# A change to a kernel

A Trainium2 kernel in raw Bass. Each change is traced through the code before it is run; then its result is given, and at the end why.

## The inputs

From the reference program:

~~~python
D_MODEL = 1024
BATCH = 1
SEQ = 128
DEPTH = 2
DEC_BATCH = 1
DEC_SEQ = 256
PAST_LEN = 128
GRID_W = 64
GDN_HEADS = 4
GDN_DK = 128
GDN_DV = 128
GDN_W = GDN_HEADS * GDN_DV
SHORT_CONV = 5
GDN_CHUNK = 64
GLA_HEADS = 4
GLA_DK = 64
GLA_DV = 128
GLA_KW = GLA_HEADS * GLA_DK
GLA_VW = GLA_HEADS * GLA_DV
GLA_RANK = 16
GLA_TAU = 16.0
GLA_CHUNK = 64
DIFF_HEADS = 4
DIFF_DH = 64
DIFF_VD = 2 * DIFF_DH
DIFF_QW = DIFF_HEADS * 2 * DIFF_DH
DIFF_VW = DIFF_HEADS * DIFF_VD
Q_BLOCK = 128
ROPE_THETA = 10000.0
MIX_W = 512
N_BRANCH = 3
N_EXPERTS = 16
N_GROUPS = 4
GROUP_SIZE = N_EXPERTS // N_GROUPS
TOP_K = 2
D_FF = 512
ALPHA = (2 * DEPTH) ** 0.25
BETA_INIT = (8 * DEPTH) ** -0.25
EPS = 1e-6
IN_SIZES = (3 * GDN_W, GDN_W, 2 * GDN_HEADS, 2 * GDN_HEADS,
            GLA_KW, GLA_KW, GLA_VW, GLA_VW, 2 * GLA_RANK,
            DIFF_QW, DIFF_QW, DIFF_VW, N_BRANCH * D_MODEL)
IN_SPLITS = tuple(sum(IN_SIZES[:i + 1]) for i in range(len(IN_SIZES) - 1))
D_IN = sum(IN_SIZES)
~~~

The reference program's inputs, by name, type and shape:

~~~text
x_prompt: float32 [1, 128, 1024]
x_sample: float32 [1, 256, 1024]
c: float32 [1, 1024]
state_gdn: float32 [1, 2, 2, 4, 128, 128]
state_gla: float32 [1, 2, 2, 4, 64, 128]
cache_k: float32 [1, 2, 128, 4, 128]
cache_v: float32 [1, 2, 128, 4, 128]
c_ctx: float32 [1024]
w_mod: float32 [2, 1024, 6144]
b_mod: float32 [2, 6144]
w_in: float32 [2, 1024, 8240]
gdn_conv: float32 [2, 5, 1536]
gdn_a_log: float32 [2, 2, 4]
gdn_dt_bias: float32 [2, 2, 4]
gdn_norm: float32 [2, 128]
gla_w_gate: float32 [2, 2, 16, 256]
gla_b_gate: float32 [2, 2, 256]
gla_norm: float32 [2, 128]
diff_lambda: float32 [2, 4, 64]
diff_norm: float32 [2, 128]
w_branch: float32 [2, 3, 512, 1024]
w_out: float32 [2, 1024, 1024]
ln_g: float32 [2, 2, 1024]
ln_b: float32 [2, 2, 1024]
router_w: float32 [1024, 16]
router_b: float32 [16]
exp_w_gate: float32 [2, 16, 1024, 512]
exp_w_up: float32 [2, 16, 1024, 512]
exp_w_down: float32 [2, 16, 512, 1024]
~~~

## The kernel

This version passes the check below. Parts that the changes do not touch are left out, as marked.

~~~python
from contextlib import ExitStack
import concourse.bass as bass
import numpy as np
from concourse import mybir
F32 = mybir.dt.float32
U32 = mybir.dt.uint32
ALU = mybir.AluOpType
ACT = mybir.ActivationFunctionType
AX = mybir.AxisListType
P = 128
D = 1024
KC = D // P
DEPTH = 2
SEQ, DEC = 128, 256
T = (SEQ + DEC) // P
TOK = T * P
# ... lines 17 to 25 left out
E = 16
NG = 4
ALPHA = (2 * DEPTH) ** 0.25
# ... lines 29 to 32 left out
CW = TOK + 2
COL = (0, SEQ + 2, SEQ + 2 + P)
IN_COL = dict(qkv=0, z=1536, ba=2048, gqk=2064, gv=2576, r=3088, lr=3600, dq=3632, dk=4144, dv=4656, merge=5168)
RING = 3
SLOTS = 64
MORE = TOK * 2 // SLOTS
JOBS = E + MORE + 2
PAIRS_MAX = (E + MORE) // 2
EP = E + 1
CHUNK_W = KC * W5
PAIRS = ((0, 0), (1, 2), (2, 1))
def lam_init(l):
    return 0.8 - 0.6 * float(np.exp(-0.3 * l))
def constants():
    k, i = np.arange(P)[:, None], np.arange(P)[None, :]
    same = (k // HALF) == (i // HALF)
    mats = dict(ident=k == i, tri0=k <= i, tri1=k >= i, ones=np.ones((P, P)))
    for n in range(LEVELS):
        b = 1 << n
        lower = (k // (2 * b) == i // (2 * b)) & (k // b % 2 == 0) & (i // b % 2 == 1)
        mats[f"level0_{n}"], mats[f"level1_{n}"] = lower, lower.T
    base = i // HALF * HALF
    for d in range(DIR):
        upto = lambda t: same & ((k <= t) if d == 0 else (k >= t))
        ref = base + (HALF // 2 if d == 0 else HALF // 2 - 1)
# ... lines 58 to 67 stand in the diff
    pos = np.arange(DEC)
    inv = np.float32(10000.0) ** (-np.arange(0, 32, 2, dtype=np.float32) / np.float32(32))
    rot = np.zeros((DEC, 2, 2, 2, 16), np.float32)
    for half, where in enumerate((pos // 64, pos % 64)):
        ang = where.astype(np.float32)[:, None] * inv[None, :]
        rot[:, 0, half] = np.cos(ang)[:, None, :]
        rot[:, 1, half, 0], rot[:, 1, half, 1] = -np.sin(ang), np.sin(ang)
    cols["rope"] = rot.reshape(2, P, 128).transpose(1, 0, 2).reshape(P, 256)
    at, where = 0, {}
    for n, m in cols.items():
        where[n] = (at, m.shape[1])
        at += m.shape[1]
    return np.ascontiguousarray(np.concatenate(list(cols.values()), axis=1), np.float32), where
def program(nc, a, consts, y_prompt, y_sample, new_gdn, new_gla, new_k, new_v):
    order, place, dense_end = [], {}, []
    _, cwhere = constants()
    with ExitStack() as ctx:
# ... lines 85 to 87 left out
        def sem(name):
            if name not in sems:
                sems[name] = ctx.enter_context(nc.semaphore(name))
            return sems[name]
        cst = sb("cst", sum(w for _, w in cwhere.values()))
        x = sb("x", T * D)
        xt = sb("xt", KC * TOK)
        ring = sb("ring", RING * CHUNK_W)
        gate = sb("gate", 2 * D)
        modt = sb("modt", DEPTH * 96)
        bcol = sb("bcol", DEPTH * 48)
        crow = sb("crow", P, 16)
        scol = sb("scol", KC * 32)
        mrow = sb("mrow", W5)
        router = sb("router", KC * E)
        rbias = sb("rbias", E)
        wsmall = sb("wsmall", DEPTH * KC * 48)
        convrow = sb("convrow", DEPTH * P, 12 * TAPS)
        convc = sb("convc", 12 * TAPS)
        par = sb("par", DEPTH * 656)
        wgate = sb("wgate", DEPTH * W5, 33)
        lrt = sb("lrt", TOK, 33)
# ... lines 110 to 113 left out
        otok = sb("otok", T * W5)
# ... lines 115 to 123 left out
        banks = [ctx.enter_context(nc.psum_tensor(f"bank{b}", [P, W5], F32)) for b in range(8)]
        bank_full = [sem(f"bank{b}_full") for b in range(8)]
        bank_free = [sem(f"bank{b}_free") for b in range(8)]
        slot_in = [sem(f"slot{s}_in") for s in range(RING)]
        def c(name, a0=None, a1=None):
            at, w = cwhere[name]
            return cst[:, at + (a0 or 0):at + (w if a1 is None else a1)]
        def fan(ap, n):
            return ap.unsqueeze(1).broadcast_to([ap.shape[0], n, ap.shape[-1]])
        def wide(ap, w):
            return ap.unsqueeze(2).broadcast_to([ap.shape[0], ap.shape[1], w])
        xv = x[:, :].rearrange("p (t d) -> p t d", t=T)
        xtv = xt[:, :].rearrange("p (k t) -> p k t", k=KC)
        gatev = gate[:, :].rearrange("p (c d) -> p c d", c=2)
        modv = modt[:, :].rearrange("p (l j c) -> p l j c", l=DEPTH, c=2)
        mod_bank = banks[7]
        qk = qkvp[:, :].rearrange("p (m w) -> p m w", m=12)
        ot = qkvp[:, 0:12 * TOK].rearrange("p (m t) -> p m t", m=12)
# ... lines 142 to 153 left out
        ov = otok[:, :].rearrange("p (t w) -> p t w", t=T)
        ring_in = [ring[:, s * CHUNK_W:(s + 1) * CHUNK_W].rearrange("p (k n) -> p k n", k=KC) for s in range(RING)]
        ring_dn = [ring[:, s * CHUNK_W:(s + 1) * CHUNK_W].rearrange("p (m n) -> p m n", m=4) for s in range(RING)]
        smv = wsmall[:, :].rearrange("p (l k n) -> p l k n", l=DEPTH, k=KC)
        rtv = router[:, :].rearrange("p (k e) -> p k e", k=KC)
# ... lines 159 to 163 left out
        jobs = ctx.enter_context(nc.sbuf_tensor("jobs", [1, 3 * JOBS + 1 + DEPTH], mybir.dt.int32))
        def col(at, n):
            return small[:, at:at + n]
        BETA, GG, GC, TOTC, EGC, ETOT, ETAIL, BEGC = (24 * n for n in range(8))
        AB, EXPA, LAM, LPROD, SS, RS, NM, SUMP, RP, ST, MV, RTR, GSEL, NMR = 192, 216, 224, 228, 360, 376, 392, 396, 400, 228, 428, 440, 1062, 1068
# ... lines 169 to 172 left out
        def take(pe, key):
            b = turn[0] % 7
            turn[0] += 1
            if filled[b]:
                pe.wait_ge(bank_free[b], filled[b])
            filled[b] += 1
            fills[key] = (b, filled[b], 0)
            return banks[b], bank_full[b]
        def full(eng, key, e=None):
            b, n, turn_ = fills[key]
            eng.wait_ge(bank_full[b], n if e is None else e * turn_ + n)
            return banks[b], bank_free[b]
        def drained(eng, key, e=None, back=0):
            b, n, turn_ = fills[key]
            eng.wait_ge(bank_free[b], n - back * turn_ if e is None else e * turn_ + (n - back * turn_))
        def arrived(eng, key, e=None):
            if key not in place:
                place[key] = len(order)
                order.append(key)
            n = place[key]
            first = 16 * (n // RING + 1)
            eng.wait_ge(slot_in[n % RING], first if e is None else e * 32 + first)
            return n % RING
        GD = dict(dt=0, a=1, lt=2, m=3, x=4, xt=5, y=6)
# ... lines 197 to 207 left out
        GL = dict(q_in=3, k_in=4, q_dec=5, k_tail=6)
# ... lines 209 to 229 left out
        EXPERT_BANKS = dict(out=(0, 1), gate=(2,), up=(3,), gather=(4, 5), turned=(6,), back=(7, 0, 1, 2, 3, 4),
# ... lines 231 to 241 left out
        def before_layer(eng, l):
# ... lines 243 to 245 left out
            return eng.value_load(jobs[0:1, BEFORE_AT + l:BEFORE_AT + l + 1], min_val=E // 2, max_val=l * PAIRS_MAX)
        def turns_of(eng, l):
            eng.wait_ge(sem("jobs_listed"), l + 1)
            return eng.value_load(jobs[0:1, TURNS_AT:TURNS_AT + 1], min_val=E // 2 - 1, max_val=PAIRS_MAX - 1)
# ... lines 250 to 258 left out
        chosen = col(RTR + 480, 48)
# ... lines 260 to 262 left out
        def branch_ot(act, l, br):
            for h in range(H):
                ps, free = full(act, ("ot", l, br, h))
                act.activation(ot[:, br * 4 + h, :], ps[:, 0:TOK], ACT.Copy).then_inc(free, 1)
        block = ctx.enter_context(nc.Block())
        def batch(l, p, d):
            return (l * 3 + p) * 2 + d
# ... lines 270 to 276 stand in the diff
            drained(pe, "cond")
            scv = scol[:, :].rearrange("p (k c) -> p k c", k=KC)
            def tokens_product(key, l, w_of, width=W5, scale_key=None):
                for t in range(T):
                    ps, ready = take(pe, (key, l, t))
                    for k in range(KC):
                        mm = pe.matmul(ps[:, 0:width], xtv[:, k, t * P:(t + 1) * P], w_of(k),
                                       start=(k == 0), stop=(k == KC - 1))
                    mm.then_inc(ready, 1)
            def transpose_x(l, which):
                for k in range(KC):
                    ps, ready = take(pe, ("xt", l, which, k))
                    for t in range(T):
                        if k == 0:
# ... lines 291 to 293 left out
                            elif t == 0:
                                pe.wait_ge(sem("x_in"), 32)
                        mm = pe.transpose(ps[:, t * P:(t + 1) * P], xv[:, t, k * P:(k + 1) * P], c("ident"))
                    mm.then_inc(ready, 1)
                drained(pe, ("xt", l, which, KC - 1))
            def finish_branch(l, br):
                pe.wait_ge(sem("branch_normed"), l * 3 + br + 1)
                for h in range(H):
                    ps, ready = take(pe, ("ot", l, br, h))
                    for t in range(T):
                        mm = pe.transpose(ps[:, t * P:(t + 1) * P], ov[:, t, h * P:(h + 1) * P], c("ident"))
                    mm.then_inc(ready, 1)
            def mod_rows(l, j):
                slot = arrived(pe, ("mod", l, j))
                ps, ready = take(pe, ("modrow", l, j))
                for k in range(KC):
                    part = k % 4 * 32
                    mm = pe.matmul(ps[part:part + 32, :], scv[:, k, :], ring_in[slot][:, k, :], start=(k < 4), stop=(k >= 4))
                mm.then_inc(ready, 1)
                chunk_end["mod", l, j] = ("modrow", l, j)
            def mod_columns(l, j):
                drained(pe, ("modrow", l, j))
                if j % 6 == 0 and l * 2 + j // 6:
# ... lines 317 to 325 stand in the diff
                    for cond in range(2):
                        ps, ready = take(pe, ("modg", l, which, half, cond))
                        for b in range(4):
                            i = 16 + 24 * which + half * 4 + b
                            mm = pe.matmul(ps[:, b * P:(b + 1) * P], modv[:, l, i, cond:cond + 1].broadcast_to([P, P]), c("ident"),
                                           start=True, stop=True)
                        mm.then_inc(ready, 1)
            ps, ready = take(pe, "mod_bias")
            pe.wait_ge(sem("mod_bias_in"), 16)
            pe.transpose(ps[:, 0:96], otok[0:96, 0:P], c("ident")[0:96, 0:96]).then_inc(ready, 1)
            for l in range(DEPTH):
                if l == 0:
# ... lines 338 to 343 stand in the diff
                transpose_x(l, 0)
                for m in range(12):
                    ps, ready = take(pe, ("qkv", l, m))
                    slot = arrived(pe, ("qkv", l, m // 4))
                    for k in range(KC):
                        mm = pe.matmul(ps[:, 0:TOK], ring_in[slot][:, k, m % 4 * P:(m % 4 + 1) * P],
# ... lines 350 to 371 stand in the diff
                for m in range(8):
                    ps, ready = take(pe, ("norm", l, m))
                    if m == 0:
                        pe.wait_ge(sem("norms_inverse"), l + 1)
                    pe.matmul(ps[:, 0:CW], c("ident")[0:8, m:m + 1].broadcast_to([8, P]), u_gdn[0:8, 1552:1552 + CW],
                              start=True, stop=True).then_inc(ready, 1)
# ... lines 378 to 387 left out
                for t in range(T):
                    for n, first in (("k", 4), ("v", 8)):
                        ps, ready = take(pe, (n + "tok", l, t))
                        for h in range(H):
                            mm = pe.transpose(ps[:, h * P:(h + 1) * P], qk[:, first + h, COL[t]:COL[t] + P],
                                              c("ident"))
# ... lines 394 to 398 left out
                for p, tiles in enumerate(PAIRS):
# ... lines 400 to 414 left out
                    for d, t in enumerate(tiles):
# ... lines 416 to 418 left out
                        for h in range(H):
                            mm = pe.transpose(ps[:, h * P:(h + 1) * P], gd(d, "xt", h), c("ident"))
                        mm.then_inc(ready, 1)
                    for v in range(1, LEVELS):
                        for d, t in enumerate(tiles):
# ... lines 424 to 426 left out
                            else:
                                ps, ready = take(pe, ("xt_new", n, v))
                                drained(pe, ("xy", n, v - 1))
                                for h in range(H):
                                    mm = pe.transpose(ps[:, h * P:(h + 1) * P], gd(d, "x", h), c("ident"))
# ... lines 432 to 481 left out
                for t in range(T):
                    ps, ready = take(pe, ("glog", l, t))
                    if t == 0:
                        drained(pe, ("lr", l))
# ... lines 486 to 491 left out
                for p, tiles in enumerate(PAIRS):
# ... lines 493 to 507 left out
                    for i, name in enumerate(("q_in", "k_in", "q_dec")):
                        ps, ready = take(pe, (name, l, p))
                        pe.wait_ge(sem("gla_decayed"), (l * 3 + p) * 4 + i + 1)
                        for d in range(DIR):
                            for hp in range(2):
                                at = (d * 2 + hp) * P
                                mm = pe.transpose(ps[:, at:at + P], gl(name)[:, at:at + P], c("ident"))
# ... lines 515 to 573 left out
                if l + 1 < DEPTH:
                    mod_rows(l + 1, 0)
                for t in range(T + 1):
# ... lines 577 to 583 left out
                    for h in range(H):
                        src = ckv[:, h * P:(h + 1) * P] if t == T else dkv[:, t, h * P:(h + 1) * P]
                        mm = pe.transpose(ps[:, h * P:(h + 1) * P], src, c("ident"))
                    mm.then_inc(ready, 1)
                for m in range(T * H + 3):
                    if m < T * H:
                        t, h = divmod(m, H)
                        if h == 0:
# ... lines 592 to 594 left out
                            for hh in range(H):
                                mm = pe.transpose(ps[:, hh * P:(hh + 1) * P], dqv[:, t, hh * P:(hh + 1) * P], c("ident"))
# ... lines 597 to 605 left out
                        if l + 1 < DEPTH and h == 1:
                            mod_columns(l + 1, t)
                            mod_rows(l + 1, t + 1)
                    if 2 <= m < T * H + 2:
# ... lines 610 to 613 left out
                        for i in range(len(tiles_k)):
                            mm = pe.transpose(ps[:, i * P:(i + 1) * P], dw(n % 2)[:, i * P:(i + 1) * P], c("ident"))
# ... lines 616 to 627 left out
                if l + 1 < DEPTH:
                    mod_columns(l + 1, 3)
                    mod_rows(l + 1, 4)
                for s in range(3):
                    for half in range(2):
# ... lines 633 to 635 left out
                        if s == half == 0:
                            finish_branch(l, 2)
                            if l + 1 < DEPTH:
                                mod_columns(l + 1, 4)
                                mod_rows(l + 1, 5)
                    if s == 0 and l + 1 < DEPTH:
# ... lines 642 to 653 left out
                for k in range(KC):
# ... lines 655 to 658 left out
                    for t in range(T):
                        mm = pe.transpose(ps[:, t * P:(t + 1) * P], mix[:, t, k * P:(k + 1) * P], c("ident"))
                    mm.then_inc(ready, 1)
                drained(pe, ("mixt", l, KC - 1))
                for half in range(2):
                    slot = arrived(pe, ("out", l, half))
                    tokens_product(("outl", half), l, lambda k: ring_in[slot][:, k, :])
# ... lines 666 to 684 stand in the diff
                for t in range(T):
                    for t2 in range(t + 1):
                        pe.matmul(ps[:, t * E:(t + 1) * E], c("tri0" if t2 == t else "ones"),
                                  chosen[:, t2 * E:(t2 + 1) * E], start=(t2 == 0), stop=(t2 == t))
                for t in range(T):
                    mm = pe.matmul(ps[:, T * E:(T + 1) * E], c("ones"), chosen[:, t * E:(t + 1) * E],
# ... lines 691 to 693 left out
                first_slot = dense_end[l] % RING
                for b in range(7):
                    pe.wait_ge(bank_free[b], filled[b])
                pe.wait_ge(sem("mod_out"), min(l * 2 + 3, DEPTH * 2))
                before = before_layer(pe, l)
                def chunk(q, j):
                    pe.wait_ge(sem(f"expert_chunk{j % RING}_in"), q * 64 + 32 * (j // RING + 1))
                    slot = (first_slot + j) % RING
# ... lines 702 to 711 left out
                def hidden(q, name, first_chunk):
                    ps = banks[EXPERT_BANKS[name][0]]
                    for part in range(2):
                        w = chunk(q, first_chunk + part)
                        for k in range(4):
                            for u in range(2):
                                at = (part * 4 + k) * P + u * SLOTS
                                mm = pe.matmul(ps[u * SLOTS:(u + 1) * SLOTS, :], xg[:, at:at + SLOTS], w[:, u, k, :],
                                               start=(part == k == 0), stop=(part == 1 and k == 3))
                        mm.then_inc(sem("expert_chunk_used") if part == 0 else sem(f"expert_{name}_full"), 1)
                def turned(q):
                    used(pe, "up", q)
                    ps = banks[EXPERT_BANKS["turned"][0]]
                    for m in range(4):
                        mm = pe.transpose(ps[:, m * P:(m + 1) * P], hact[:, m * P:(m + 1) * P], c("ident"))
                    mm.then_inc(sem("expert_turned_full"), 1)
                def choice(q):
                    pe.wait_ge(sem("hot_gated"), q + 1)
                    ps = banks[EXPERT_BANKS["choice"][0]]
                    for t in range(T):
                        mm = pe.transpose(ps[:, t * P:(t + 1) * P], hotg[:, t, :, :].rearrange("p u s -> p (u s)"), c("ident"))
# ... lines 733 to 784 left out
                    choice(n + 1)
                last = turns + before
                added(pe, last, 2)
                output(last)
                back(last, lambda k: added(pe, last, k))
                used(pe, "back", last, 2 * T - 1)
# ... lines 791 to 801 stand in the diff
                "mod": lambda l, j: rows(a["w_mod"][l])[:, :, j * W5:(j + 1) * W5],
                "qkv": lambda l, j: rows(a["w_in"][l])[:, :, j * W5:(j + 1) * W5],
                "merge": lambda l, j: rows(a["w_in"][l])[:, :, IN_COL["merge"] + j * W5:IN_COL["merge"] + (j + 1) * W5],
                "out": lambda l, j: rows(a["w_out"][l])[:, :, j * W5:(j + 1) * W5],
                "branch": lambda l, s: a["w_branch"][l, s].rearrange("(m p) n -> p m n", p=P),
            }
            for name in ("gqk", "gv", "z", "r", "dq", "dk", "dv"):
                source[name] = lambda l, j, name=name: rows(a["w_in"][l])[:, :, IN_COL[name]:IN_COL[name] + W5]
            def load(key):
                name, l, j = key
                slot = place[key] % RING
                sp.dma_start((ring_dn if name == "branch" else ring_in)[slot], source[name](l, j)).then_inc(slot_in[slot], 16)
            def load_pair(l, j, experts):
                slot = (dense_end[l] + j) % RING
                for u, e in enumerate(experts):
                    part = j % 2
                    if j < 4:
                        src = rows(a["exp_w_gate" if j < 2 else "exp_w_up"][l, e])[:, part * 4:(part + 1) * 4, :]
                    else:
                        src = rows(a["exp_w_down"][l, e])[:, :, part * W5:(part + 1) * W5]
                    at = slot * CHUNK_W + u * CHUNK_W // 2
                    sp.dma_start(ring[:, at:at + CHUNK_W // 2].rearrange("p (k n) -> p k n", k=4), src)\
                        .then_inc(sem(f"expert_chunk{j % RING}_in"), 16)
            def pair_used(j, q):
                if j == 0:
                    sp.wait_ge(sem("expert_up_full"), q + 1)
                elif j in (1, 2):
                    sp.wait_ge(sem("expert_out_full"), q * 2 + j)
                elif j == 4:
                    sp.wait_ge(sem("expert_gate_full"), q + 1)
                else:
                    sp.wait_ge(sem("expert_chunk_used"), q * 2 + (1 if j == 3 else 2))
            def reusable(n):
                full(sp, chunk_end[order[n]])
# ... lines 836 to 841 stand in the diff
                        reusable(n - RING)
                    load(order[n])
                for j in range(RING):
                    reusable(dense_end[l] - RING + j)
                    load_pair(l, j, (0, 1))
                before = before_layer(sp, l)
                for j in range(RING, 6):
                    pair_used(j, before)
                    load_pair(l, j, (0, 1))
                turns = turns_of(sp, l)
                with sp.Fori(0, turns) as i:
                    n = i + before
                    experts = [sp.value_load(jobs[0:1, bass.ds(i * 2 + (W_AT + 2 + u), 1)], min_val=0, max_val=E - 1)
                               for u in range(2)]
                    for j in range(6):
                        pair_used(j, n if j < RING else n + 1)
                        load_pair(l, j, experts)
                last = turns + before
            sp.wait_ge(sem("experts_done"), DEPTH)
        @block.gpsimd
        def _(pool):
# ... lines 863 to 867 left out
            for l in range(DEPTH):
                pin = sem(f"params{l}_in")
                pool.dma_start(smv[:, l, :, 0:16], a["w_in"][l, :, IN_COL["ba"]:IN_COL["ba"] + 16].rearrange("(k p) n -> p k n", p=P)).then_inc(pin, 16)
                pool.dma_start(smv[:, l, :, 16:48], a["w_in"][l, :, IN_COL["lr"]:IN_COL["lr"] + 32].rearrange("(k p) n -> p k n", p=P)).then_inc(pin, 16)
# ... lines 872 to 883 left out
            pool.dma_start(rtv, a["router_w"].rearrange("(k p) e -> p k e", p=P)).then_inc(sem("router_in"), 16)
            pool.dma_start(rbias[:, :], a["router_b"].partition_broadcast(P)).then_inc(sem("router_in"), 16)
            link(pool.memset(wgate[0:32, :], 0.0))
            for l in range(DEPTH):
# ... lines 888 to 895 left out
            for l in range(DEPTH):
# ... lines 897 to 915 left out
                def scale_gate(i):
                    name, v, at = (("z", zv, 16), ("r", rv, 144))[i]
                    if i == 0 and l == 0:
                        pool.wait_ge(sem("norms_in"), 16 * 3 * DEPTH)
# ... lines 920 to 930 left out
                for p, tiles in enumerate(PAIRS):
                    for d, t in enumerate(tiles):
# ... lines 933 to 943 left out
                        pool.tensor_tensor(gd(d, "m").rearrange("p (h i) -> p h i", h=H), fan(c("ident"), H),
# ... lines 945 to 992 left out
            pool.wait_ge(sem("x_ready"), DEPTH * 2 * T)
            pool.dma_start(y_prompt[0], xv[:, 0, :]).then_inc(sem("outputs"), 16)
            pool.dma_start(y_sample[0].rearrange("(t p) d -> p t d", p=P), xv[:, 1:3, :]).then_inc(sem("outputs"), 16)
            pool.wait_ge(sem("outputs"), 16 * (2 * DEPTH + 2))
            pool.wait_ge(sem("kv_out"), 32 * DEPTH)
            pool.wait_ge(sem("gla_out"), 64 * DEPTH)
        @block.scalar
        def _(act):
# ... lines 1001 to 1008 left out
            def centre(l, which):
# ... lines 1010 to 1012 left out
                for t in range(T):
                    act.activation(xv[:, t, :], xv[:, t, :], ACT.Identity, bias=col(NMR + t, 1), scale=col(RS + t, 1))\
                        .then_inc(sem("ln_centred"), 1)
            def gates_out(l, which):
# ... lines 1017 to 1019 left out
                    act.wait_ge(sem("x_ready"), l * 2 * T)
                for half in range(2):
                    for cond in range(2):
                        ps, free = full(act, ("modg", l, which, half, cond))
                        act.activation(gatev[:, cond, half * W5:(half + 1) * W5], ps[:, :], ACT.Copy).then_inc(free, 1)
            ps, free = full(act, "cond")
# ... lines 1026 to 1031 stand in the diff
            for l in range(DEPTH):
                if l == 0:
                    for j in range(6):
                        mod_rows_in(0, j)
                for m in range(12):
                    ps, free = full(act, ("qkv", l, m))
                    if m == 0:
                        if l:
                            act.wait_ge(sem("mixed"), l)
                        act.wait_ge(sem("pads"), l + 1)
                    act.activation(qk[:, m, 2:2 + SEQ], ps[:, 0:SEQ], ACT.Copy)
                    act.activation(qk[:, m, 4 + SEQ:4 + TOK], ps[:, SEQ:TOK], ACT.Copy).then_inc(free, 1)
                    if m > 1:
# ... lines 1045 to 1050 stand in the diff
                act.activation(col(AB, 24).rearrange("p (t c) -> p t c", t=T), bav[:, :, 8:16], ACT.Copy).then_inc(free, 1)
                ps, free = full(act, ("lr", l))
                act.activation(lrt[0:32, :], ps[0:32, 0:TOK], ACT.Copy).then_inc(free, 1)
                act.wait_ge(sem("decay_in"), l + 1)
                link(act.activation(col(GC, 24), col(AB, 24), ACT.Abs))
                link(act.activation(col(GC, 24), col(GC, 24), ACT.Exp, scale=-1.0))
# ... lines 1057 to 1068 left out
                for t in range(T):
                    for n, v in (("k", ktok), ("v", vtok)):
                        ps, free = full(act, (n + "tok", l, t))
                        act.activation(v[:, t, :], ps[:, :], ACT.Copy).then_inc(free, 1)
                for p, tiles in enumerate(PAIRS):
# ... lines 1074 to 1078 left out
                    for d in range(DIR):
                        ps, free = full(act, ("x0", batch(l, p, d)))
                        act.activation(gd(d, "x"), ps[:, :], ACT.Copy).then_inc(free, 1)
                    for v in range(1, LEVELS):
                        for d in range(DIR):
                            ps, free = full(act, ("y", batch(l, p, d), v))
                            act.activation(gd(d, "y"), ps[:, :], ACT.Copy).then_inc(free, 1)
# ... lines 1086 to 1088 left out
                for t in range(T):
                    ps, free = full(act, ("gqk", l, t))
                    act.activation(gqkv[:, t, 0:256], ps[:, 0:256], ACT.Copy, scale=GLA_DK ** -0.5)
                    act.activation(gqkv[:, t, 256:512], ps[:, 256:512], ACT.Copy).then_inc(free, 1)
                for t in range(T):
                    ps, free = full(act, ("gv", l, t))
                    act.activation(gvv[:, t, :], ps[:, :], ACT.Copy).then_inc(free, 1)
# ... lines 1096 to 1105 left out
                for p in range(3):
# ... lines 1107 to 1121 left out
                    for hh in range(2):
                        ins = act.activation(gl_qz[hh * 64:hh * 64 + 64, hh * W5:(hh + 1) * W5], ps[hh * 64:hh * 64 + 64, :], ACT.Copy)
                    ins.then_inc(free, 1)
                    ps, free = full(act, ("k_in", l, p))
                    act.activation(gl_k, ps[:, :], ACT.Copy).then_inc(free, 1)
                    ps, free = full(act, ("q_dec", l, p))
                    act.activation(gl_dec, ps[:, :], ACT.Copy).then_inc(free, 1)
# ... lines 1129 to 1131 left out
                for name, v in (("dq", dqv), ("dk", dkv), ("dv", dvv)):
                    for t in range(T):
                        ps, free = full(act, (name, l, t))
                        act.activation(v[:, t, :], ps[:, :], ACT.Copy).then_inc(free, 1)
                if l + 1 < DEPTH:
# ... lines 1137 to 1139 left out
                for t in range(T + 1):
                    ps, free = full(act, ("kt", l, t))
                    act.activation(dk_all[:, :, t * P:(t + 1) * P], ps[:, :].rearrange("p (h i) -> p h i", h=H), ACT.Copy).then_inc(free, 1)
                for m in range(T * H + 2):
                    if m < T * H:
                        t, h = divmod(m, H)
                        n = l * T * H + m
                        if h == 0:
# ... lines 1148 to 1152 left out
                            for s in range(2):
                                ins = act.activation(u_att[s * 64:s * 64 + 64, s * W5:(s + 1) * W5], ps[s * 64:s * 64 + 64, :], ACT.Copy)
# ... lines 1155 to 1163 left out
                        if l + 1 < DEPTH and h == 1:
                            mod_rows_in(l + 1, t + 1)
                    if m > 1:
# ... lines 1167 to 1171 left out
                        act.activation(dwt(n % 2)[:, 0:nk], ps[:, 0:nk], ACT.Copy).then_inc(free, 1)
                if l + 1 < DEPTH:
# ... lines 1174 to 1176 left out
                for s in range(3):
                    for half in range(2):
                        for t in range(T):
# ... lines 1180 to 1183 left out
                                drained(act, ("branch", l, s - 1, T - 1, 1))
                            act.activation(mg[:, t, half * W5:(half + 1) * W5], ps[:, :], ACT.Sigmoid).then_inc(free, 1)
                        if s == half == 0 and l + 1 < DEPTH:
                            mod_rows_in(l + 1, 5)
                for k in range(KC):
                    ps, free = full(act, ("mixt", l, k))
# ... lines 1190 to 1201 stand in the diff
                        ps, free = made(act, "gather", q + l, half)
                        act.activation(xg[:, half * W5:(half + 1) * W5], ps[:, :], ACT.Copy).then_inc(free, 1)
                def gate_silu(q):
                    ps, free = made(act, "gate", q)
                    act.activation(ag, ps[:, :], ACT.Silu).then_inc(free, 1)
                def turned_in(q):
                    ps, free = made(act, "turned", q)
                    act.activation(ht, ps[:, :], ACT.Copy).then_inc(free, 1)
                def choice_in(q):
                    ps, free = made(act, "choice", q)
                    act.activation(hott, ps[:, 0:TOK], ACT.Copy).then_inc(free, 1)
                def output_in(q):
                    for half in range(2):
                        ps, free = made(act, "out", q, half)
                        act.activation(oe[:, half * W5:(half + 1) * W5], ps[:, :], ACT.Copy).then_inc(free, 1)
# ... lines 1217 to 1232 left out
        def _(dve):
# ... lines 1234 to 1238 left out
            def statistics(t, half):
                ins = dve.bn_stats(col(ST + t * 12 + half * 6, 6), xv[:, t, half * W5:(half + 1) * W5])
                link(ins)
            def layer_norm(l, which):
# ... lines 1243 to 1252 left out
                def weight(t):
                    dve.wait_ge(sem("ln_centred"), n * T + t + 1)
                    dve.tensor_tensor(xv[:, t, :], xv[:, t, :], lnp[:, 0:D], ALU.mult).then_inc(sem("ln_weighted"), 1)
                def bias(t):
                    dve.wait_ge(sem("ln_weighted"), n * T + t + 1)
                    dve.tensor_tensor(xv[:, t, :], xv[:, t, :], lnp[:, D:2 * D], ALU.add).then_inc(sem("x_ready"), 1)
# ... lines 1259 to 1263 left out
            def modulate(l, which):
                shift, scale = (0, 8) if which == 0 else (24, 32)
                dve.wait_ge(sem("mod_out"), l * 2 + which + 1)
                for k in range(KC):
                    ps, free = full(dve, ("xt", l, which, k))
                    dve.tensor_scalar(xtv[:, k, 0:SEQ], ps[:, 0:SEQ], modv[:, l, scale + k, 0:1], modv[:, l, shift + k, 0:1],
                                      ALU.mult, ALU.add)
                    dve.tensor_scalar(xtv[:, k, SEQ:], ps[:, SEQ:TOK], modv[:, l, scale + k, 1:2], modv[:, l, shift + k, 1:2],
                                      ALU.mult, ALU.add).then_inc(free, 1)
            def finish(l, br):
                o12 = otok[:, :].rearrange("p (n w) -> p n w", w=P)
                sq = (u_gdn, u_gla, u_att)[br][:, 0:T * W5]
                link(dve.tensor_tensor(sq, otok[:, :], otok[:, :], ALU.mult))
# ... lines 1277 to 1288 left out
            def mod_out(l, which):
                dve.wait_ge(sem("mod_done"), l * 2 + which + 1)
                at = l * 48 + which * 24
                dve.tensor_tensor(modt[:, 2 * at:2 * at + 48].rearrange("p (i c) -> p i c", c=2),
                                  mod_bank[:, 2 * at:2 * at + 48].rearrange("p (i c) -> p i c", c=2),
                                  wide(bcol[:, at:at + 24], 2), ALU.add).then_inc(sem("mod_out"), 1)
            dve.memset(scol[:, :], 0.0).then_inc(sem("condition_padded"), 1)
            ps, free = full(dve, "mod_bias")
            dve.tensor_copy(bcol[:, :], ps[:, 0:96]).then_inc(free, 1)
            drained(dve, "mod_bias")
            for at in (8, 32, 56, 80):
                link(dve.tensor_scalar(bcol[:, at:at + 8], bcol[:, at:at + 8], 1.0, None, ALU.add))
            dve.memset(col(1010, 1), EPS).then_inc(sem("eps_set"), 1)
# ... lines 1302 to 1307 stand in the diff
                modulate(l, 0)
                for m in range(12):
                    tmp = conv_out(m)
                    drained(dve, ("qkv", l, m))
                    if m > 1:
                        dve.wait_ge(sem("silu_done"), l * 12 + m - 1)
# ... lines 1314 to 1320 left out
                drained(dve, ("ba", l))
# ... lines 1322 to 1345 left out
                for p, tiles in enumerate(PAIRS):
# ... lines 1347 to 1363 left out
                    for d, t in enumerate(tiles):
                        n = batch(l, p, d)
                        dve.wait_ge(sem("level_part"), level_count(l, p, d, 0))
                        dve.tensor_tensor(h4(gd(d, "xt")), fan(c("ident"), H), h4(gd(d, "m")), ALU.subtract).then_inc(sem("inv_start"), 1)
# ... lines 1368 to 1443 left out
                for p, tiles in enumerate(PAIRS):
                    for name, src, key in (("q_in", 0, "gla_rel"), ("k_in", 256, "gla_rel"), ("q_dec", 0, "gla_sum"), ("k_tail", 256, "gla_tail")):
                        drained(dve, (key, l, p))
# ... lines 1447 to 1508 left out
                mod_out(l, 1)
# ... lines 1510 to 1546 left out
                for s in range(3):
                    for t in range(T):
                        for half in range(2):
# ... lines 1550 to 1555 left out
                            else:
                                dve.tensor_tensor(tmp, mg[:, t, cut], ps[:, :], ALU.mult).then_inc(free, 1)
                                drained(dve, ("branch", l, s, t, half))
                                ins = dve.tensor_tensor(mix[:, t, cut], mix[:, t, cut], tmp, ALU.add)
                                if s == 2 and t == T - 1 and half == 1:
                                    ins.then_inc(sem("mixed"), 1)
                                else:
# ... lines 1563 to 1568 stand in the diff
                        cut = slice(half * W5, (half + 1) * W5)
                        ps, free = full(dve, (("outl", half), l, t))
                        dve.tensor_tensor(tmp, gatev[:, min(t, 1), cut], ps[:, :], ALU.mult).then_inc(free, 1)
                        drained(dve, (("outl", half), l, t))
                        link(dve.scalar_tensor_tensor(out=xv[:, t, cut], in0=xv[:, t, cut], scalar=ALPHA, in1=tmp, op0=ALU.mult, op1=ALU.add))
                        statistics(t, half)
                layer_norm(l, 0)
                modulate(l, 1)
                sc, bi, cm, eq, rk, gs, gr = (RTR + at for at in (0, 48, 96, 288, 480, 528, 540))
                drained(dve, ("router", l))
# ... lines 1579 to 1590 left out
                    link(dve.tensor_tensor(b3, b3, fan(c("before"), n), ALU.mult))
# ... lines 1592 to 1608 left out
                link(dve.tensor_tensor(gates[:, :, 0:E], col(sc, 48).rearrange("p (t e) -> p t e", t=T), wide(col(RS, T), E), ALU.mult))
# ... lines 1610 to 1614 left out
                link(dve.tensor_scalar(places[:, :, 0:E], col(bi, 48).rearrange("p (t e) -> p t e", t=T), -1.0, None, ALU.add))
                num, mor, inc = (small[0:1, RTR + at:RTR + at + E] for at in (0, 16, 32))
# ... lines 1617 to 1645 left out
                for s in range(2, TOK // SLOTS):
                    link(dve.scalar_tensor_tensor(out=mor, in0=num, scalar=float(SLOTS * s), in1=mor, op0=ALU.is_gt, op1=ALU.add))
                link(dve.tensor_tensor_scan(inc, c("ones")[0:1, 0:E], mor, 0.0, ALU.mult, ALU.add))
                nj = JOBS - E
                ja = otok[0:1, 2 * W5:2 * W5 + nj * E].rearrange("p (j e) -> p j e", j=nj)
                je, jc = (otok[0:1, 2 * W5 + at:2 * W5 + at + nj] for at in (nj * E, nj * (E + 1)))
                idx = c("slots")[0:1, 0:nj]
                link(dve.tensor_tensor(ja, fan(inc, nj), wide(idx, E), ALU.is_le))
# ... lines 1654 to 1658 left out
                link(dve.tensor_scalar(jc, jc, float(TOK - SLOTS), 0.0, ALU.min, ALU.max))
                pairs, total = otok[0:1, 2 * W5 + nj * (E + 2):2 * W5 + nj * (E + 3)], small[0:1, 1060:1061]
                link(dve.tensor_scalar(pairs, idx, 2.0, None, ALU.mult))
                link(dve.tensor_tensor(pairs, pairs, inc[:, E - 1:E].broadcast_to([1, nj]), ALU.is_lt))
# ... lines 1663 to 1665 left out
                for at in (W_AT, X_AT):
                    link(dve.tensor_copy(jobs[0:1, at:at + E], c("slots")[0:1, 0:E]))
                link(dve.tensor_scalar(jobs[0:1, S_AT:S_AT + E], c("slots")[0:1, 0:E], 0.0, None, ALU.mult))
                link(dve.tensor_copy(jobs[0:1, X_AT + E:X_AT + JOBS], je))
                link(dve.tensor_scalar(je, je, float(E - 1), None, ALU.min))
                link(dve.tensor_copy(jobs[0:1, W_AT + E:W_AT + JOBS], je))
                link(dve.tensor_copy(jobs[0:1, S_AT + E:S_AT + JOBS], jc))
                if l == 0:
                    link(dve.tensor_scalar(total, num[:, 0:1], float(E // 2), None, ALU.add))
                else:
                    link(dve.tensor_tensor(total, total, num[:, 0:1], ALU.add))
                    link(dve.tensor_scalar(total, total, float(E // 2), None, ALU.add))
                if l + 1 < DEPTH:
                    link(dve.tensor_copy(jobs[0:1, BEFORE_AT + l + 1:BEFORE_AT + l + 2], total))
                dve.tensor_scalar(jobs[0:1, TURNS_AT:TURNS_AT + 1], num[:, 0:1], float(E // 2 - 1), None, ALU.add)\
# ... lines 1681 to 1686 left out
                with dve.Fori(0, turns) as i:
# ... lines 1688 to 1691 left out
                    experts, firsts = ([dve.value_load(jobs[0:1, bass.ds(i * 2 + (at + 4 + u), 1)], min_val=0, max_val=top)
                                        for u in range(2)] for at, top in ((X_AT, E), (S_AT, TOK - SLOTS)))
# ... lines 1694 to 1701 left out
                for t in range(T):
                    link(dve.tensor_tensor(yacc[:, t, :], yacc[:, t, :], gatev[:, min(t, 1), :], ALU.mult))
                    link(dve.scalar_tensor_tensor(out=xv[:, t, :], in0=xv[:, t, :], scalar=ALPHA, in1=yacc[:, t, :], op0=ALU.mult, op1=ALU.add))
# ... lines 1705 to 1707 left out
_INS = ["x_prompt", "x_sample", "c", "state_gdn", "state_gla", "cache_k", "cache_v", "c_ctx", "w_mod", "b_mod", "w_in",
        "gdn_conv", "gdn_a_log", "gdn_dt_bias", "gdn_norm", "gla_w_gate", "gla_b_gate", "gla_norm", "diff_lambda",
        "diff_norm", "w_branch", "w_out", "ln_g", "ln_b", "router_w", "router_b", "exp_w_gate", "exp_w_up", "exp_w_down"]
_OUTS = [("y_prompt", (1, SEQ, D)), ("y_sample", (1, DEC, D)), ("new_gdn", (1, DEPTH, 2, H, P, P)),
         ("new_gla", (1, DEPTH, 2, H, GLA_DK, P)), ("new_k", (1, DEPTH, SEQ, H, P)), ("new_v", (1, DEPTH, SEQ, H, P))]
def kernel(**inputs):
# ... lines 1714 to 1720 left out
    dram = {n: nc.dram_tensor(n, v.shape, _mybir.dt.from_np(v.dtype), kind="ExternalInput").ap() for n, v in arrays.items()}
    outs = [nc.dram_tensor(n, shape, F32, kind="ExternalOutput").ap() for n, shape in _OUTS]
# ... lines 1723 to 1725 left out
~~~

## The check

Each version is built for the chip and then run in the instruction-level simulator with its race detector on. The run must end, and the outputs must be finite and agree with the reference within bounds. A version can fail by a data race, a semaphore race, a deadlock, NaN or inf, wrong values, a read of memory that it has not written, or a refusal by the build. The simulator fills memory that was never written with NaN and refuses most reads of bytes that still belong to an earlier tile.

## Change 1, to the kernel above

~~~diff
--- before.py
+++ after.py
@@ -58,10 +58,11 @@
         mats[f"sum{d}"] = upto(i)
         mats[f"rel{d}"] = upto(i).astype(float) - upto(ref).astype(float)
         mats[f"tail{d}"] = same.astype(float) - upto(i).astype(float)
-    cols = {n: np.asarray(m, np.float32) for n, m in mats.items()}
+    cols = dict(ident=np.asarray(mats.pop("ident"), np.float32),
+                fold=(k % 32 == np.arange(32)[None, :]).astype(np.float32))
+    cols.update({n: np.asarray(m, np.float32) for n, m in mats.items()})
     cols["slots"] = np.broadcast_to(np.arange(TOK, dtype=np.float32)[None, :], (P, TOK))
     cols["unit"] = np.broadcast_to(np.arange(15)[None, :] == 7, (P, 15)).astype(np.float32)
-    cols["mod_sum"] = (np.arange(P)[:, None] % 32 == np.arange(2)[None, :]).astype(np.float32)
     cols["chunks"] = (k // HALF == np.arange(2)[None, :]).astype(np.float32)
     e, f = np.arange(4)[:, None], np.arange(4)[None, :]
     cols["before"] = np.broadcast_to((f < e).astype(np.float32).reshape(1, 16), (P, 16))
@@ -270,7 +271,7 @@
         @block.tensor
         def _(pe):
             pe.sem_inc(sem("expert_back_free"), len(EXPERT_BANKS["back"]))
-            pe.wait_ge(sem("consts_in"), 16)
+            pe.wait_ge(sem("first_consts_in"), 16)
             pe.wait_ge(sem("cond_in"), 32)
             ps, ready = take(pe, "cond")
             pe.transpose(ps[:, 0:16], crow[0:16, :], c("ident")[0:16, 0:16]).then_inc(ready, 1)
@@ -317,9 +318,23 @@
                     pe.wait_ge(sem("mod_out"), l * 2 + j // 6)
                 for b in range(4):
                     at = (l * 48 + j * 4 + b) * 2
-                    mm = pe.matmul(mod_bank[:, at:at + 2], mrow[:, b * P:(b + 1) * P], c("mod_sum"), start=True, stop=True)
+                    mm = pe.matmul(mod_bank[:, at:at + 2], mrow[:, b * P:(b + 1) * P], c("fold", 0, 2), start=True, stop=True)
                 if j % 6 == 5:
                     mm.then_inc(sem("mod_done"), 1)
+            def narrow_rows(ps, cleared, w_of):
+                if cleared:
+                    pe.wait_ge(sem("narrow_cleared"), cleared)
+                for k in range(KC):
+                    w = w_of(k)
+                    part = k % 4 * 32
+                    mm = pe.matmul(ps[part:part + w.shape[-1], 0:TOK], w, xtv[:, k, :], start=(k < 4), stop=(k >= 4))
+                return mm
+            def fold_tokens(key, copied):
+                ps, ready = take(pe, key)
+                pe.wait_ge(sem("narrow_copied"), copied)
+                for t in range(T):
+                    mm = pe.matmul(ps[:, t * E:(t + 1) * E], otok[:, t * P:(t + 1) * P], c("fold", 0, E), start=True, stop=True)
+                mm.then_inc(ready, 1)
             def gate_rows(l, which):
                 pe.wait_ge(sem("mod_out"), l * 2 + which + 1)
                 for half in range(2):
@@ -338,6 +353,8 @@
                     for j in range(6):
                         mod_rows(0, j)
                         mod_columns(0, j)
+                if l == 0:
+                    pe.wait_ge(sem("consts_in"), 16)
                 pe.wait_ge(sem(f"params{l}_in"), 16 * 7)
                 ps, ready = take(pe, ("taps", l))
                 pe.transpose(ps[:, 0:60], convrow[:, l * P:(l + 1) * P], c("ident")[0:60, 0:60]).then_inc(ready, 1)
@@ -350,22 +367,18 @@
                                        xtv[:, k, :], start=(k == 0), stop=(k == KC - 1))
                     mm.then_inc(ready, 1)
                     chunk_end["qkv", l, m // 4] = ("qkv", l, m)
-                ps, ready = take(pe, ("ba", l))
-                for t in range(T):
-                    for k in range(KC):
-                        mm = pe.matmul(ps[:, t * 16:(t + 1) * 16], xtv[:, k, t * P:(t + 1) * P],
-                                       smv[:, l, k, 0:16], start=(k == 0), stop=(k == KC - 1))
-                mm.then_inc(ready, 1)
-                ps, ready = take(pe, ("lr", l))
-                for k in range(KC):
-                    mm = pe.matmul(ps[0:32, 0:TOK], smv[:, l, k, 16:48], xtv[:, k, :],
-                                   start=(k == 0), stop=(k == KC - 1))
-                mm.then_inc(ready, 1)
+                narrow_rows(mod_bank, l * 2 + 1, lambda k: smv[:, l, k, 0:16]).then_inc(sem("narrow_rows"), 1)
+                ps, ready = take(pe, ("lr_rows", l))
+                narrow_rows(ps, None, lambda k: smv[:, l, k, 16:48]).then_inc(ready, 1)
                 ps, ready = take(pe, ("ss", l))
                 for m in range(8):
                     pe.wait_ge(sem("squares"), l * 8 + m + 1)
                     pe.matmul(ps[0:8, 0:CW], c("unit", 7 - m, 15 - m), square(m), start=(m == 0), stop=(m == 7))\
                         .then_inc(ready if m == 7 else sem("squares_summed"), 1)
+                fold_tokens(("ba", l), l * 2 + 1)
+                ps, ready = take(pe, ("lr", l))
+                drained(pe, ("lr_rows", l))
+                pe.matmul(ps[0:32, 0:TOK], c("fold"), otok[:, TOK:2 * TOK], start=True, stop=True).then_inc(ready, 1)
                 slot = arrived(pe, ("z", l, 0))
                 tokens_product("z", l, lambda k: ring_in[slot][:, k, :])
                 chunk_end["z", l, 0] = ("z", l, T - 1)
@@ -666,19 +679,16 @@
                     chunk_end["out", l, half] = (("outl", half), l, T - 1)
                 gate_rows(l, 1)
                 transpose_x(l, 1)
-                ps, ready = take(pe, ("router", l))
                 pe.wait_ge(sem("router_in"), 32)
-                for t in range(T):
-                    for k in range(KC):
-                        mm = pe.matmul(ps[:, t * E:(t + 1) * E], xtv[:, k, t * P:(t + 1) * P], rtv[:, k, :],
-                                       start=(k == 0), stop=(k == KC - 1))
-                mm.then_inc(ready, 1)
+                narrow_rows(mod_bank, l * 2 + 2, lambda k: rtv[:, k, :]).then_inc(sem("narrow_rows"), 1)
                 for t in range(T):
                     for half in range(2):
                         ps, ready = take(pe, ("htok", l, t, half))
                         for k in range(4):
                             mm = pe.transpose(ps[:, k * P:(k + 1) * P], xtv[:, half * 4 + k, t * P:(t + 1) * P], c("ident"))
                         mm.then_inc(ready, 1)
+                    if t == 0:
+                        fold_tokens(("router", l), l * 2 + 2)
                 drained(pe, ("htok", l, T - 1, 1))
                 ps, ready = take(pe, ("places", l))
                 pe.wait_ge(sem("chosen"), l + 1)
@@ -791,11 +801,9 @@
                 pe.sem_inc(sem("experts_done"), 1)
         @block.sync
         def _(sp):
-            sp.dma_start(cst[:, :], consts).then_inc(sem("consts_in"), 16)
+            sp.dma_start(cst[:, 0:P + 32], consts[:, 0:P + 32]).then_inc(sem("first_consts_in"), 16)
             sp.dma_start(crow[0:8, :], a["c_ctx"].rearrange("(k p) -> k p", p=P)).then_inc(sem("cond_in"), 16)
             sp.dma_start(crow[8:16, :], a["c"].rearrange("b (k p) -> (b k) p", p=P)).then_inc(sem("cond_in"), 16)
-            sp.dma_start(xv[:, 0, :], a["x_prompt"][0]).then_inc(sem("x_in"), 16)
-            sp.dma_start(xv[:, 1:3, :], a["x_sample"][0].rearrange("(t p) d -> p t d", p=P)).then_inc(sem("x_in"), 16)
             sp.dma_start(otok[0:96, 0:P], a["b_mod"].rearrange("l (j p) -> (l j) p", p=P)).then_inc(sem("mod_bias_in"), 16)
             rows = lambda w: w.rearrange("(k p) n -> p k n", p=P)
             source = {
@@ -836,6 +844,10 @@
             for l in range(DEPTH):
                 first = dense_end[l - 1] if l else 0
                 for n in range(first, dense_end[l]):
+                    if l == 0 and n == RING:
+                        sp.dma_start(cst[:, P + 32:], consts[:, P + 32:]).then_inc(sem("consts_in"), 16)
+                        sp.dma_start(xv[:, 0, :], a["x_prompt"][0]).then_inc(sem("x_in"), 16)
+                        sp.dma_start(xv[:, 1:3, :], a["x_sample"][0].rearrange("(t p) d -> p t d", p=P)).then_inc(sem("x_in"), 16)
                     if l and n < first + RING:
                         pair_used(n - first, last)
                     elif n >= RING:
@@ -1026,6 +1038,9 @@
             act.wait_ge(sem("condition_padded"), 1)
             act.activation(scol[:, :].rearrange("p (k c) -> p k c", k=KC)[:, :, 0:2], ps[:, 0:16].rearrange("p (c k) -> p k c", c=2),
                            ACT.Silu).then_inc(free, 1)
+            def narrow_in(n):
+                act.wait_ge(sem("narrow_rows"), n)
+                act.activation(otok[:, 0:TOK], mod_bank[:, 0:TOK], ACT.Copy).then_inc(sem("narrow_copied"), 1)
             def mod_rows_in(l, j):
                 ps, free = full(act, ("modrow", l, j))
                 act.activation(mrow[:, :], ps[:, :], ACT.Copy).then_inc(free, 1)
@@ -1045,6 +1060,9 @@
                         silu(act, l, m - 2)
                 silu(act, l, 10)
                 silu(act, l, 11)
+                narrow_in(l * 2 + 1)
+                ps, free = full(act, ("lr_rows", l))
+                act.activation(otok[:, TOK:2 * TOK], ps[:, 0:TOK], ACT.Copy).then_inc(free, 1)
                 ps, free = full(act, ("ba", l))
                 bav = ps[:, 0:48].rearrange("p (t c) -> p t c", t=T)
                 act.activation(col(BETA, 24).rearrange("p (t c) -> p t c", t=T), bav[:, :, 0:8], ACT.Sigmoid)
@@ -1190,12 +1208,14 @@
                     act.activation(xtv[:, k, :], ps[:, 0:TOK], ACT.Copy).then_inc(free, 1)
                 gates_out(l, 1)
                 centre(l, 0)
-                ps, free = full(act, ("router", l))
-                act.activation(col(RTR, 48), ps[:, 0:48], ACT.Sigmoid).then_inc(free, 1)
+                narrow_in(l * 2 + 2)
                 for t in range(T):
                     for half in range(2):
                         ps, free = full(act, ("htok", l, t, half))
                         act.activation(htok[:, t, half * W5:(half + 1) * W5], ps[:, :], ACT.Copy).then_inc(free, 1)
+                    if t == 0:
+                        ps, free = full(act, ("router", l))
+                        act.activation(col(RTR, 48), ps[:, 0:48], ACT.Sigmoid).then_inc(free, 1)
                 before = before_layer(act, l)
                 def tokens_in(q):
                     for half in range(2):
@@ -1302,6 +1322,8 @@
             for l in range(DEPTH):
                 if l == 0:
                     mod_out(0, 0)
+                    dve.wait_ge(sem("mod_out"), 1)
+                dve.memset(mod_bank[:, 0:TOK], 0.0).then_inc(sem("narrow_cleared"), 1)
                 ps, free = full(dve, ("taps", l))
                 dve.tensor_copy(convc[:, :], ps[:, 0:60]).then_inc(free, 1)
                 drained(dve, ("taps", l))
@@ -1563,6 +1585,8 @@
                                     link(ins)
                 if l + 1 < DEPTH:
                     mod_out(l + 1, 0)
+                dve.wait_ge(sem("mod_out"), min(l * 2 + 3, DEPTH * 2))
+                dve.memset(mod_bank[:, 0:TOK], 0.0).then_inc(sem("narrow_cleared"), 1)
                 drained(dve, ("modg", l, 0, 1, 1))
                 for half in range(2):
                     for t in range(T):
~~~

### Trace

1. Hunks in order.
 - constants: `ident` goes first in `cst`, a new `fold` (128x32) second, `mod_sum` goes.
 - PE start: waits `first_consts_in` in place of `consts_in`.
 - PE `mod_columns`: `c("fold", 0, 2)`; new helpers `narrow_rows` and `fold_tokens`.
 - PE layer 0: wait `consts_in` before taps.
 - PE ba/lr: row products into `mod_bank` (bank 7) and a taken bank `lr_rows`; folds placed after `ss`.
 - PE router: rows into `mod_bank`, fold after the two `htok` fills of t=0.
 - SP: `cst[:, 0:160]` first; the rest and x at n == RING.
 - ACT: `narrow_in` writes `otok[:, 0:384]`, the lr copy writes `otok[:, 384:768]`; router sigmoid moved.
 - DVE: two memsets of `mod_bank[:, 0:384]` per layer, semaphore `narrow_cleared`.

2. Constants. `mats.pop("ident")` runs before `cols.update`, so ident stands at 0:128 and fold at 128:160, and P + 32 = 160 matches the first DMA. `k % 32 == arange(32)` is [128, 32]; its columns 0 and 1 equal the old `mod_sum`. `c("fold", 0, 2)` gives at:at+2. `k` is still the [P,1] array, as the later `chunks` line needs.

3. Which PE instructions use cst before `consts_in`? The cond transpose, mod_bias transpose and `mod_columns` use only ident and fold, both in the first DMA. Taps, `unit` and `tri0` come after `pe.wait_ge(sem("consts_in"), 16)`. DVE's layer body starts with `full(dve, ("taps", l))`, behind that wait. Any hidden waits of other engines on `consts_in` would be unchanged in value (16); the visible uses of ident on Pool depend on later PE results.

4. Can the later DMA starve anything? `order` is filled by the tensor block, traced first. At n = 0, 1, 2 no wait is met; at n = 3 the three DMAs are issued before `reusable(0)`. So SP has no wait ahead of them, and PE's `x_in >= 32` and `consts_in >= 16` are always reached.

5. Arithmetic of the rows. For k = 0..3, parts 0, 32, 64, 96 with start; k = 4..7 accumulate in the same quadrants. The Trainium skill's PSUM page says a `first_mm` matmul clears bits over its bank and written quadrants, so the four groups do not clear each other. M = 16 clears and sets a whole quadrant's columns, but later matmuls name the same 16 partitions. Partitions 16..31 of each quadrant keep the memset zeros. For lr, M = 32 covers all 128 partitions, so no memset is needed.

6. Folds. ba: `otok[:, t*128:(t+1)*128].T @ fold[:, 0:16]` gives [128 tokens, 16] at t*16, 48 columns as ACT reads. Zeros times fold columns 0..15 add nothing, and rows 16..31 meet zeros of `fold` in any case, but ACT's copy reads those rows too, so they have to be written; the memset does that. lr: `fold.T @ otok[:, 384:768]` gives [32, 384], as the copy to `lrt` reads. Router has the same form as ba with `rtv[:, k, :]` of width 16. Output starts at 0/32/64/96 as in `mod_rows`. Operands are SBUF fp32, outputs are PSUM fp32.

7. Counts. DVE clears: layer 0 gives 1, 2; layer 1 gives 3, 4. PE waits l*2+1 and l*2+2: 1, 2, 3, 4. `narrow_rows` and `narrow_copied` follow the same numbers. Each has one producer engine.

8. Does a clear destroy modulation columns still wanted? Layer 0, first clear: `mod_out(0, 0)`, then a wait for `mod_out >= 1`; columns 0:48 are already read. Columns 48:96 are written by `mod_columns(0, 6..11)`, which do not appear before `fold_tokens` in the printed PE code. They then land behind PE's `narrow_copied` wait, so ACT's read of bank 7 is over. Second clear in layer 0 comes after `mod_out(1, 0)` with a wait for 3; columns 96:144 are read. Layer 1: the second clear waits min(5, 4) = 4, met by `mod_out(1, 1)`.

9. Layer 1, first clear: who last used bank 7? The expert "back" fills use it. Is the memset ordered behind them? PE waits for `used(pe, "back", last, 2 * T - 1)`; DVE accumulates into `yacc`, then runs linked operations and `layer_norm` before the next layer. The precise read line is omitted, but its result feeds the linked `yacc` multiply. ACT's narrow read number 2 precedes PE's `fold_tokens(("router", l), ...)` and so the experts. No bank collision follows from the printed lines.

10. Who else holds `otok`? First layer: the b_mod DMA into `otok[0:96, 0:P]` and PE's mod_bias transpose precede `narrow_rows`; the skill's TensorE page says matmuls complete in program order, and ACT waits on the later one. Router: `finish_branch` reads of otok precede `narrow_rows` on PE. DVE's job lists start at 2*W5 = 1024, above 768. The second ACT copy (384:768) is covered by `drained(pe, ("lr_rows", l))`, and the first by `narrow_copied`. Branch outputs overwrite otok only after later PE products. Whether `square(m)` or `tmp` share otok is in lines left out.

11. Does the new order of takes block? PE takes lr_rows, ss, ba, lr. ACT serves narrow_in, lr_rows, ba, lr in that order. Each take waits for the fill seven takes earlier, a qkv fill that ACT has drained before `narrow_in`. For the router, PE takes htok(0,0), htok(0,1), router, htok(1,0); ACT's `if t == 0` block has the same order. All keys are defined before ACT and DVE trace them.

12. Now ba is filled after `ss`, which waits for `squares`. Would the producer of `squares` sit behind ba? If ACT made them after its ba reads, or DVE after `drained(dve, ("ba", l))`, there would be a cycle. The producing lines are omitted. The printed ACT run from `silu(act, l, 11)` to the ba sigmoid contains none; DVE has seven omitted lines before `drained(dve, ("ba", l))`, and Pool has its own omitted block. This stays unproved, with nothing printed that makes the cycle.

13. Second clear against PE: does DVE wait on something behind narrow row product 2? The memset precedes the outl loop, and PE reaches the product only after outl, `layer_norm` and `modulate`-fed x transposes. No cycle arises. `drained(dve, ("router", l))` is met by ACT's sigmoid, which needs PE's fold and the two htok copies, neither of which needs DVE's later work.

14. Space: `cst` grows by 32 - 2 = 30 columns, 120 bytes per partition; no other buffer is added.

15. Weighing. No printed line yields a fault. The riskiest access is the bank 7 clear against modulation columns and ACT's copy, closed by `dve.wait_ge(sem("mod_out"), min(l * 2 + 3, DEPTH * 2))` and by `pe.wait_ge(sem("narrow_copied"), copied)`. The remaining doubt is the unseen producer of `squares` (deadlock) and unseen scratch in otok (race). The forecast is a pass.

Verdict before the run: it passes the check (chance of passing: 77 in 100).

### Result

The version passed the check.

## Why change 1 passed

A near version failed with a semaphore race:

~~~text
SemaphoreRace: SP (I-5867) increments semaphore 120:consts_in from 16 to 32 and is not ordered after PE (I-54)'s wait for it >= 16, which can be met by SP (I-5860) (incremented it to 16) and also by this update: on hardware the wait may pass after either.
~~~

From that version to this one:

~~~diff
--- before.py
+++ after.py
@@ -272,5 +272,5 @@
         def _(pe):
             pe.sem_inc(sem("expert_back_free"), len(EXPERT_BANKS["back"]))
-            pe.wait_ge(sem("consts_in"), 16)
+            pe.wait_ge(sem("first_consts_in"), 16)
             pe.wait_ge(sem("cond_in"), 32)
             ps, ready = take(pe, "cond")
@@ -355,5 +355,5 @@
                         mod_columns(0, j)
                 if l == 0:
-                    pe.wait_ge(sem("consts_in"), 32)
+                    pe.wait_ge(sem("consts_in"), 16)
                 pe.wait_ge(sem(f"params{l}_in"), 16 * 7)
                 ps, ready = take(pe, ("taps", l))
@@ -802,5 +802,5 @@
         @block.sync
         def _(sp):
-            sp.dma_start(cst[:, 0:P + 32], consts[:, 0:P + 32]).then_inc(sem("consts_in"), 16)
+            sp.dma_start(cst[:, 0:P + 32], consts[:, 0:P + 32]).then_inc(sem("first_consts_in"), 16)
             sp.dma_start(crow[0:8, :], a["c_ctx"].rearrange("(k p) -> k p", p=P)).then_inc(sem("cond_in"), 16)
             sp.dma_start(crow[8:16, :], a["c"].rearrange("b (k p) -> (b k) p", p=P)).then_inc(sem("cond_in"), 16)
~~~

The change loads `cst` by two DMAs: columns 0:160 first, and at `n == RING` the rest, issued before `reusable(0)`, so SP meets no wait between them. Both may be in flight while PE waits for the first. The split could most easily have broken there.

The line that keeps it right is `.then_inc(sem("first_consts_in"), 16)`, paired with `pe.wait_ge(sem("first_consts_in"), 16)`. The second DMA then raises `consts_in` alone from 0 to 16, and the wait before taps can only mean that the rest has landed.

The near version put both DMAs on `consts_in`, with PE waiting for 16 and later 32. Its message says that SP (I-5867) raises the semaphore from 16 to 32 and is not ordered after PE (I-54)'s wait for 16, which either increment can meet. I-5860 and I-5867 are likely the two `cst` loads. The deciding rule is the message's. The Trainium skill's DMA page gives the mechanism: up to 16 engines each add 1, so two DMAs in flight on one semaphore can fill a count before the earlier one has landed. PE's wait for 16 could then pass before the first load has landed (on a chip: not run).

The bank 7 clears hold by the `mod_out` waits before layer 0's first clear and before each second clear, and by the `narrow_copied` wait in `fold_tokens`; that layer 1's first clear comes after the experts' use of bank 7 rests on left-out lines.

The trace in hindsight. The forecast was right. Steps 7, 8 and 11 support the pass, but step 15 ranks bank 7 as riskiest and no step asks whether two DMAs could meet one `consts_in` wait; steps 3 and 4 check only order of use and reachability.

Step 3 is false in "DVE's layer body starts with `full(dve, ("taps", l))`": `mod_out(0, 0)`, a wait and the memset come first (none reads `cst`). Step 13 is false in "`modulate`-fed x transposes": the transposes feed `modulate`, which reads `("xt", l, which, k)`.

Steps 3 (hidden waits), 9, 10 and 12 rest on left-out lines. For this simulated run the pass settles step 12's possible cycle through `squares` and step 10's scratch doubt.

To carry over. When one load is split into two DMAs that can be in flight together, check that each part has its own semaphore wherever a wait must tell the first part's completion from the second's.
